# A change to a kernel

A Trainium2 kernel in raw Bass. Each change is traced through the code before it is run; then its result is given, and at the end why.

## The inputs

From the reference program:

~~~python
D_MODEL = 1024
BATCH = 1
SEQ = 1024
DEPTH = 1
CHUNK = 64
Q_BLOCK = 2 * CHUNK
D_MIX = D_MODEL
ATTN_HEADS = 8
HEAD_DIM = 64
D_ATTN = ATTN_HEADS * HEAD_DIM
D_CONV = D_MIX - D_ATTN
CONV_WIDTH = 3
N_EXPERTS = 32
TOP_K = 4
D_EXPERT = D_MODEL
SWIGLU_LIMIT = 7.0
SWIGLU_ALPHA = 1.702
MOE_BLOCK = 128
N_MOD = 6
EPS = 1e-6
SPLITS = (D_ATTN, 2 * D_ATTN, 3 * D_ATTN, 3 * D_ATTN + ATTN_HEADS,
          3 * D_ATTN + ATTN_HEADS + D_CONV, 3 * D_ATTN + ATTN_HEADS + 2 * D_CONV)
D_IN_PROJ = 3 * D_ATTN + ATTN_HEADS + 3 * D_CONV
kernel_name = "hybrid_fox_shortconv_moe_adaln"
_drawn_inputs = setup_inputs
def setup_inputs(seed: int = 0) -> dict:
    key = jax.random.key(seed)
    ks = jax.random.split(key, 20)
    L, D = DEPTH, D_MODEL
    nrm = jax.random.normal
    return {
        "x": nrm(ks[0], (BATCH, SEQ, D), jnp.float32),
        "c": nrm(ks[1], (BATCH, D), jnp.float32),
        "w_ada": nrm(ks[2], (L, D, N_MOD * D), jnp.float32) * (0.5 * D ** -0.5),
        "b_ada": nrm(ks[3], (L, N_MOD * D), jnp.float32) * 0.01,
        "norm1_w": 1.0 + 0.1 * nrm(ks[4], (L, D), jnp.float32),
        "w_in": nrm(ks[5], (L, D, D_IN_PROJ), jnp.float32) * D ** -0.5,
        "b_forget": 3.0 + 0.5 * nrm(ks[6], (L, ATTN_HEADS), jnp.float32),
        "q_norm_w": 1.0 + 0.1 * nrm(ks[7], (L, HEAD_DIM), jnp.float32),
        "k_norm_w": 1.0 + 0.1 * nrm(ks[8], (L, HEAD_DIM), jnp.float32),
        "conv_w": nrm(ks[9], (L, CONV_WIDTH, D_CONV), jnp.float32) * CONV_WIDTH ** -0.5,
        "attn_out_norm_w": 1.0 + 0.1 * nrm(ks[10], (L, D_ATTN), jnp.float32),
        "conv_out_norm_w": 1.0 + 0.1 * nrm(ks[11], (L, D_CONV), jnp.float32),
        "w_out": nrm(ks[12], (L, D_MIX, D), jnp.float32) * D_MIX ** -0.5,
        "norm2_w": 1.0 + 0.1 * nrm(ks[13], (L, D), jnp.float32),
        "w_router": nrm(ks[14], (L, D, N_EXPERTS), jnp.float32) * D ** -0.5,
        "b_router": nrm(ks[15], (L, N_EXPERTS), jnp.float32) * 0.01,
        "w_gate_up": nrm(ks[16], (L, N_EXPERTS, D, 2 * D_EXPERT), jnp.float32) * D ** -0.5,
        "b_gate_up": nrm(ks[17], (L, N_EXPERTS, 2 * D_EXPERT), jnp.float32) * 0.01,
        "w_down": nrm(ks[18], (L, N_EXPERTS, D_EXPERT, D), jnp.float32) * D_EXPERT ** -0.5,
        "b_down": nrm(ks[19], (L, N_EXPERTS, D), jnp.float32) * 0.01,
    }
def setup_inputs(seed=0):
    import zlib
    import numpy as np
    out = dict(_drawn_inputs(seed))
    spreads = {}
    factors = {'b_ada': 3.027,
     'q_norm_w': 3.563,
     'k_norm_w': 3.945,
     'b_router': 6.101,
     'b_gate_up': 29.273,
     'b_down': 35.677}
    for name, (base, spread) in spreads.items():
        noise = np.random.default_rng([zlib.crc32(name.encode()), seed]).standard_normal(out[name].shape)
        drawn = base * np.exp(spread * noise) if base else spread * noise
        out[name] = __import__('jax').numpy.asarray(drawn.astype(out[name].dtype))
    for name, factor in factors.items():
        out[name] = (out[name] * factor).astype(out[name].dtype)
    return out
~~~

## The kernel

This version passes the check below. Parts that the changes do not touch are left out, as marked.

~~~python
import math
from contextlib import ExitStack
import concourse.bass as bass
from concourse import mybir
ALU = mybir.AluOpType
ACT = mybir.ActivationFunctionType
AX_X = mybir.AxisListType.X
F32 = mybir.dt.float32
F32R = mybir.dt.float32r
BF16 = mybir.dt.bfloat16
I32 = mybir.dt.int32
U32 = mybir.dt.uint32
P = 128
EPS = 1e-6
NEG = -(2.0 ** 100)
class Chain:
    def __init__(self, eng, sem, start=0):
        self.eng, self.sem, self.start, self.n = eng, sem, start, 0
    def link(self, ins):
        ins.then_inc(self.sem, 1)
        self.n += 1
        self.eng.wait_ge(self.sem, self.start + self.n)
class Shared:
    def semaphores(self, nc):
        self.held = []
        def sem(name):
            self.held.append(nc.alloc_semaphore(name=name))
            return self.held[-1]
        self.idle = sem(f"idle{nc.next_id()}")
        return sem
    def settle(self, eng):
        eng.sem_inc(self.idle, 1)
# ... lines 33 to 39 stand in the diff
    s.H, s.HD = a["b_forget"].shape[1], a["q_norm_w"].shape[1]
    s.DA, s.DC = s.H * s.HD, a["conv_w"].shape[2]
    s.CT = s.DC // P
    s.E, s.TOPK = a["w_gate_up"].shape[1], 4
    s.GB = 256
    s.HALF = 512
    assert s.T == s.D == 1024 and s.DA == s.DC == 512 and s.HD == 64 and s.E == 32
    def sb(name, shape, dt, stack=ctx):
        return stack.enter_context(nc.sbuf_tensor(name, shape, dt))
    s.sb = sb
    dram = lambda name, shape, dt: nc.dram_tensor(name, shape, dt).ap()
    s.q_d = dram("q_d", [2, s.DA, s.T], F32)
    s.k_d = dram("k_d", [2, s.DA, s.T], F32)
# ... lines 53 to 60 stand in the diff
    s.eps = sb("eps", [P, 1], F32)
    s.ones_row = sb("ones_row", [1, P], F32)
    s.ones_all = sb("ones_all", [P, P], F32)
    s.csilu = sb("csilu", [P, s.KT], F32)
    s.topw_all = sb("topw_all", [P, s.NT, s.TOPK], F32)
    s.table = sb("table", [1, 2, s.E + 1], I32)
    s.gate2 = sb("gate2", [P, s.D], F32)
    s.mask = sb("mask", [P, P], F32R)
    s.ident_r = sb("ident_r", [P, P], F32R)
    s.psum = ctx.enter_context(nc.psum_tensor("psum", [P, 8, 512], F32))
    return s
def project_block(nc, s, a):
    T, D, NT, KT, CT, H, HD, HALF = s.T, s.D, s.NT, s.KT, s.CT, s.H, s.HD, s.HALF
    SW = 256
    PIECE = 2
    NP = KT // PIECE
    psum = s.psum
    DA, DC = s.DA, s.DC
    NADA = 2 * D // SW
    f0 = 3 * DA
    g0 = f0 + H
    slabs = []
    for base, kind in ((0, "q"), (DA, "k")):
        slabs += [(kind, base + j * SW, SW, j * SW // P) for j in range(DA // SW)]
    slabs += [("v", 2 * DA + j * SW, SW, j) for j in range(DA // SW)]
    slabs += [("f", f0, P, 0)]
    for j in range(DC // SW):
# ... lines 88 to 100 left out
    with ExitStack() as ctx:
        def sb(name, shape, dt, stack=ctx):
            return stack.enter_context(nc.sbuf_tensor(name, shape, dt))
        sem = s.semaphores(nc)
# ... lines 105 to 129 left out
        nolist = sb("a_nolist", [P, s.E * T // P, 3], I32)
        with ExitStack() as early:
            xin = sb("a_xin", [P, NT, D], F32, early)
# ... lines 133 to 182 left out
        with nc.Block() as block:
            @block.sync
            def _(sp):
                sp.dma_start(cT[:, :], a["c"].rearrange("a (k p) -> p (a k)", p=P)).then_inc(c_in, 16)
                for r in range(NADA):
                    if r >= 2:
                        sp.wait_ge(ada_mm, r - 1)
                    sp.dma_start(raw[r % 2][:, :, :],
                                 a["w_ada"][0].rearrange("(k p) n -> p k n", p=P)[:, :, r * SW:(r + 1) * SW]
                                 ).then_inc(ada_in[r % 2], 16)
                for j, (_, col, w, _) in enumerate(slabs):
                    if j < 2:
                        sp.wait_ge(ada_mm, NADA - 1 + j)
                    else:
                        sp.wait_ge(wlo_ok, NP * (j - 1))
                    sp.dma_start(raw[j % 2][:, :, 0:w],
                                 a["w_in"][0].rearrange("(k p) n -> p k n", p=P)[:, :, col:col + w]
                                 ).then_inc(slab_in[j % 2], 16)
            @block.gpsimd
            def _(pool):
                own = Chain(pool, pool_own)
                own.link(nc.gpsimd.memset(s.ident[:, :], 0.0))
                own.link(nc.gpsimd.affine_select(out=s.ident[:, :], in_=s.ident[:, :], compare_op=ALU.not_equal,
                                                 fill=1.0, base=0, pattern=[[-1, P]], channel_multiplier=1))
                own.link(nc.gpsimd.memset(headmean[:, :], 0.0))
                for h in range(2):
# ... lines 209 to 218 stand in the diff
                pool.sem_inc(consts, 1)
                pool.dma_start(s.list_d.rearrange("(p n) a -> p n a", p=P), nolist[:, :, :]).then_inc(nolist_st, 16)
                for k, n in enumerate(qk_units):
                    if k >= 2:
                        pool.wait_ge(ms_mm, k - 1)
                    pool.wait_ge(ev_act, evacuated(n)[1])
                    nc.gpsimd.tensor_tensor(sq[k % 2][:, :], qraw[k % 2][:, :], qraw[k % 2][:, :],
                                            ALU.mult).then_inc(sq_ok, 1)
                    if k >= 2:
                        store_q(pool, k - 2)
                store_q(pool, NQK - 2)
                store_q(pool, NQK - 1)
                for m, n in enumerate(v_units):
                    j, _, _, i, t0 = units[n]
                    pool.wait_ge(ev_dve, evacuated(n)[1])
                    g = SW // HD
                    pool.dma_start(s.v_d[i * P:(i + 1) * P, t0 * g:(t0 + 1) * g, :, :], vst[m % 2][:, :, :, :].bitcast(F32)
                                   ).then_inc(v_st[m % 2], 16)
                pool.wait_ge(hT_mm, 16)
                own.link(nc.gpsimd.memset(pone[:, :], 1.0))
                own.link(nc.gpsimd.memset(mone[:, :], -1.0))
                for i in range(2):
                    own.link(nc.gpsimd.memset(ucv[i][:, 0:2], 0.0))
                pool.sem_inc(consts, 1)
                pool.wait_ge(ext_ok, 2)
                for r, (qs, ks) in enumerate(((chi, mone), (clo, mone), (pone, chi), (pone, clo))):
# ... lines 245 to 260 left out
            def _(act):
# ... lines 262 to 266 left out
                loads = [(n1w[:, :], col(a["norm1_w"], P)), (bf[:, :], col(a["b_forget"], H)),
                         (cnw[:, :], col(a["conv_out_norm_w"], P)), (brow[:, :], a["b_ada"][0:1, 0:2 * D])]
# ... lines 269 to 276 left out
                for i in range(NT):
# ... lines 278 to 282 left out
                    if i % 4 == 3:
                        act.wait_ge(squares, i + 1)
                        act.wait_ge(consts, 1)
                        nc.scalar.activation(rs[:, i - 3:i + 1], ss[:, i - 3:i + 1], ACT.Sqrt, bias=s.eps[:, :],
                                             scale=1.0 / D).then_inc(xrs_ok, 1)
# ... lines 288 to 348 left out
            def _(dve):
                own = Chain(dve, dve_own)
                dve.wait_ge(csilu_e, 1)
                own.link(nc.vector.tensor_scalar(ce[:, KT:2 * KT], ce[:, 0:KT], 1.0, None, ALU.add))
# ... lines 353 to 363 left out
                for r in range(NADA):
# ... lines 365 to 367 left out
                    nc.vector.tensor_tensor(mod_row[r % 2][:, :], psum[0:1, r % 4, 0:SW],
                                            brow[:, r * SW:(r + 1) * SW], ALU.add).then_inc(modrow_ok, 1)
# ... lines 370 to 372 left out
                nc.vector.scalar_tensor_tensor(gain1[:, :], psum[:, 4, KT:2 * KT], 1.0, n1w[:, :],
                                               ALU.add, ALU.mult).then_inc(mod_ok, 1)
# ... lines 375 to 388 left out
                for u in range(2):
                    for kt in range(KT):
# ... lines 391 to 394 left out
                        nc.vector.tensor_scalar(h32[n % 2][:, :], psum[:, 5 + n % 3, :], gain1[:, kt:kt + 1],
                                                shift1[:, kt:kt + 1], ALU.mult, ALU.add).then_inc(h32_ok, 1)
# ... lines 397 to 410 left out
                for n, (j, kind, ct, h, tile) in enumerate(units):
# ... lines 412 to 424 left out
                    elif kind == "f":
# ... lines 426 to 428 left out
                        nc.vector.tensor_scalar(fz[:, :], src[0:H, :], bf[:, 0:1], None, ALU.add).then_inc(fz_ok, 1)
# ... lines 430 to 438 left out
                        own.link(nc.vector.tensor_tensor_scan(cum[:, part], pone[:, part], fz[:, :], first,
                                                              ALU.mult, ALU.add))
                        dve.sem_inc(fl_ok, 1)
                        dve.sem_inc(ev_dve, 1)
# ... lines 443 to 446 left out
                    elif kind == "u":
# ... lines 448 to 450 left out
                        dve.sem_inc(ev_dve, 1)
                        if h:
# ... lines 453 to 455 left out
                            for tap in (1, 2):
                                own.link(nc.vector.scalar_tensor_tensor(s.convn[:, tile, :], uc[:, tap:tap + T],
                                                                        cvw[:, tap, tile:tile + 1], s.convn[:, tile, :],
                                                                        ALU.mult, ALU.add))
                    elif kind == "gb":
                        dve.wait_ge(unit_mm, n + 1)
                        own.link(nc.vector.tensor_tensor(s.convn[:, tile, part], src, s.convn[:, tile, part], ALU.mult))
                        dve.sem_inc(ev_dve, 1)
                        dve.sem_inc(ylast, 1)
# ... lines 465 to 527 left out
def attention_block(nc, s, a):
    T, D, NT, KT, H, HD = s.T, s.D, s.NT, s.KT, s.H, s.HD
# ... lines 530 to 537 left out
    NPIECE = 4 * D // PW * KT
# ... lines 539 to 559 left out
    ring = []
# ... lines 561 to 566 left out
    with ExitStack() as ctx:
        def sb(name, shape, dt):
            return ctx.enter_context(nc.sbuf_tensor(name, shape, dt))
        sem = s.semaphores(nc)
# ... lines 571 to 597 left out
        with nc.Block() as block:
# ... lines 599 to 623 left out
            def _(pool):
# ... lines 625 to 627 left out
                nc.gpsimd.affine_select(out=mask32[:, :], in_=mask32[:, :], compare_op=ALU.is_ge, fill=-NEG, base=0,
                                        pattern=[[-1, P]], channel_multiplier=1).then_inc(mask_ok, 1)
                own.link(nc.gpsimd.memset(s.modacc[:, :], 0.0))
                pool.dma_start(s.modacc[0:1, :], a["b_ada"][0:1, 2 * D:6 * D]).then_inc(bada_in, 16)
                def fetch(r):
                    k, at = r % KT, 2 * D + r // KT * PW
# ... lines 634 to 637 left out
                for r in range(NPIECE):
# ... lines 639 to 643 left out
                    own.link(nc.gpsimd.tensor_tensor(s.modacc[:, cols], s.modacc[:, cols], wp[r % 2][:, :], ALU.add))
# ... lines 645 to 789 left out
def mixer_block(nc, s, a):
    T, D, NT, KT, CT, E, K4 = s.T, s.D, s.NT, s.KT, s.CT, s.E, s.TOPK
    psum = s.psum
    SL = 512
    NS = D // SL
    PIECE = 2
    NP = KT // PIECE
    with ExitStack() as ctx:
        def sb(name, shape, dt):
            return ctx.enter_context(nc.sbuf_tensor(name, shape, dt))
        sem = s.semaphores(nc)
# ... lines 801 to 803 left out
        gate1 = sb("c_gate1", [P, D], F32)
        awbc = sb("c_awbc", [P, s.DA], F32)
        n2bc = sb("c_n2bc", [P, D], F32)
        gain2, shift2 = sb("c_gain2", [P, D], F32), sb("c_shift2", [P, D], F32)
        wr = sb("c_wr", [P, KT, E], F32)
        brbc = sb("c_brbc", [P, E], F32)
        xt = [sb(f"c_xt{i}", [P, D], F32) for i in range(2)]
# ... lines 811 to 815 left out
        xn2 = [sb(f"c_xn2_{i}", [P, D], F32) for i in range(2)]
        h2T = [sb(f"c_h2T{i}", [P, KT, P], F32) for i in range(2)]
        dump, adump = sb("c_dump", [P, D], F32), sb("c_adump", [P, s.DA], F32)
# ... lines 819 to 839 left out
        x1_st, xn_st = [sem(f"c_x1_st{i}") for i in range(2)], [sem(f"c_xn_st{i}") for i in range(2)]
# ... lines 841 to 860 left out
        with nc.Block() as block:
            @block.sync
            def _(sp):
                for dst, src in ((n2bc[:, :], a["norm2_w"].broadcast_to([P, D])),
# ... lines 865 to 872 left out
                def step(t, b):
# ... lines 874 to 876 left out
                    if past(i, 2):
                        sp.wait_ge(xn2_ok, i - 1)
                        s.settle(sp)
                        sp.wait_ge(x1_st[b], 8 * (i - b))
                    sp.dma_start(xt[b][:, :], a["x"][0, bass.ds(i * P, P), :]).then_inc(x_in[b], 16)
# ... lines 882 to 888 left out
                sp.dma_start(s.topw_d[0:T * K4, :].rearrange("(t p r) a -> p t (r a)", p=P, r=K4),
# ... lines 890 to 893 left out
            def _(pool):
# ... lines 895 to 897 left out
                own.link(nc.gpsimd.affine_select(out=tri32, in_=tri32, compare_op=ALU.is_gt, fill=0.0, base=0,
                                                 pattern=[[1, P]], channel_multiplier=-1))
# ... lines 900 to 902 left out
                own.link(nc.gpsimd.iota(hotpos[:, 0, :].bitcast(I32), pattern=[[1, E]], base=0, channel_multiplier=0))
                own.link(nc.gpsimd.tensor_copy(iota_e[:, :], hotpos[:, 0, :].bitcast(I32)))
                own.link(nc.gpsimd.iota(hotpos[:, 1, 0:NT].bitcast(I32), pattern=[[P, NT]], base=0, channel_multiplier=1))
                own.link(nc.gpsimd.tensor_copy(tokf[:, :], hotpos[:, 1, 0:NT].bitcast(I32)))
                pool.sem_inc(consts, 1)
                def step(t, b):
# ... lines 909 to 912 left out
                    s.settle(pool)
                    for r in range(K4):
                        pool.indirect_dma_start(
                            out=s.list_d[:, :], out_offset=bass.IndirectOffsetOnAxis(ap=slot[b][r][:, :], axis=0),
                            in_=entry[b][r][:, :], in_offset=None).then_inc(list_st[b], 16)
# ... lines 918 to 921 left out
            def _(act):
# ... lines 923 to 925 left out
                    for q in range(NP):
                        part = slice(PIECE * q, PIECE * (q + 1))
                        nc.scalar.activation(whi[j][:, part, :], wraw[:, part, :], ACT.Copy).then_inc(whi_ok, 1)
                split(0)
                for g, dst in enumerate((gate1, s.gate2, shift2)):
                    act.wait_ge(bc_mm, g + 1)
                    nc.scalar.activation(dst[:, :], psum[:, 2 * g:2 * g + 2, :].rearrange("p b n -> p (b n)"),
                                         ACT.Copy).then_inc(bc_ok, 1)
                split(1)
                def mean_square(i, b):
                    if past(i, 1):
                        act.wait_ge(assq, i)
                    nc.scalar.activation(adump[:, :], s.attn[:, bass.ds(i, 1), :].rearrange("p a n -> p (a n)"),
                                         ACT.Square, accum_out=st[b][:, 0:1]).then_inc(assq, 1)
                    act.wait_ge(assq, i + 1)
                    nc.scalar.activation(st[b][:, 1:2], st[b][:, 0:1], ACT.Sqrt, bias=s.eps[:, :],
                                         scale=1.0 / s.DA).then_inc(ars_ok, 1)
                    nc.scalar.activation(cthi[b][:, :, :], s.convn[:, :, bass.ds(i * P, P)], ACT.Copy).then_inc(athi_ok, 1)
                def attention_hi(i, b):
                    act.wait_ge(at_mm, i + 1)
                    nc.scalar.activation(athi[b][:, :], psum[:, 4, :], ACT.Copy).then_inc(athi_ok, 1)
                def h2(i, b):
                    act.wait_ge(xn2_ok, i + 1)
                    act.dma_start(s.xn_d[bass.ds(i * P, P), :], xn2[b][:, :]).then_inc(xn_st[b], 16)
                    act.wait_ge(h2_mm, i + 1)
                    nc.scalar.activation(h2T[b][:, :, :].rearrange("p k n -> p (k n)"),
# ... lines 952 to 958 stand in the diff
                    act.wait_ge(ssq2, i + 1)
                    nc.scalar.activation(st[b][:, 4:5], st[b][:, 3:4], ACT.Sqrt, bias=s.eps[:, :],
                                         scale=1.0 / D).then_inc(xrs_ok, 1)
                def step(t, b):
                    if there(t + 1):
                        mean_square(t + 1, 1 - b)
                        attention_hi(t + 1, 1 - b)
                    if there(t - 1):
                        h2(t - 1, 1 - b)
                    if there(t):
                        x1_square(t, b)
                act.wait_ge(gain_ok, 1)
                act.wait_ge(consts, 1)
                steps(act, step)
                act.wait_ge(slot_ok, NT)
                nc.scalar.activation(s.topw_all[:, :, :], s.topw_all[:, :, :], ACT.Exp).then_inc(tope_ok, 1)
                for b in range(2):
                    act.wait_ge(x1_st[b], 16 * NT // 2)
                    act.wait_ge(xn_st[b], 16 * NT // 2)
            @block.vector
            def _(dve):
                for j in range(NS):
                    for q in range(NP):
                        part = slice(PIECE * q, PIECE * (q + 1))
                        dve.wait_ge(whi_ok, NP * j + q + 1)
                        nc.vector.tensor_tensor(wlo[j][:, part, :], wraw[:, part, :],
                                                whi[j][:, part, :].bitcast(F32), ALU.subtract).then_inc(wlo_ok, 1)
                    if j == 0:
# ... lines 987 to 989 left out
                        nc.vector.scalar_tensor_tensor(gain2[:, :], psum[:, 6:8, :].rearrange("p b n -> p (b n)"), 1.0,
                                                       n2bc[:, :], ALU.add, ALU.mult).then_inc(gain_ok, 1)
                dve.wait_ge(bc_ok, 3)
                dve.wait_ge(gain_ok, 1)
                def attention_norm(i, b):
# ... lines 995 to 998 left out
                    nc.vector.scalar_tensor_tensor(an[b][:, :], s.attn[:, bass.ds(i, 1), :].rearrange("p a n -> p (a n)"),
                                                   row[:, 2:3], awbc[:, :], ALU.mult, ALU.mult).then_inc(an_ok, 1)
                    dve.wait_ge(athi_ok, 2 * i + 1)
                    nc.vector.tensor_tensor(ctlo[b][:, :, :], s.convn[:, :, bass.ds(i * P, P)],
# ... lines 1003 to 1007 left out
                def residual(i, b):
# ... lines 1009 to 1015 left out
                    nc.vector.tensor_tensor(xt[b][:, :], xn2[b][:, :], xt[b][:, :], ALU.add).then_inc(x1_ok, 1)
                def norm2(i, b):
# ... lines 1018 to 1021 left out
                    own.link(nc.vector.scalar_tensor_tensor(xn2[b][:, :], xt[b][:, :], row[:, 5:6], gain2[:, :],
                                                            ALU.mult, ALU.mult))
                    nc.vector.tensor_tensor(xn2[b][:, :], xn2[b][:, :], shift2[:, :], ALU.add).then_inc(xn2_ok, 1)
                def choose(i, b):
                    own = Chain(dve, choose_own, CHOOSE * i)
                    dve.wait_ge(lg_mm, i + 1)
                    own.link(nc.vector.tensor_tensor(lg[:, :], psum[:, 7, 0:E], brbc[:, :], ALU.add))
                    s.settle(dve)
                    own.link(nc.vector.max(top[:, :], lg[:, :]))
                    s.settle(dve)
                    own.link(nc.vector.max_index(topi[:, :], top[:, :], lg[:, :]))
                    own.link(nc.vector.tensor_copy(topf[:, :], topi[:, 0:K4]))
                    nc.vector.tensor_scalar(s.topw_all[:, bass.ds(i, 1), :].rearrange("p a r -> p (a r)"),
# ... lines 1035 to 1038 left out
                    nc.vector.tensor_tensor(hotpos[:, 0, :], hot[:, 0, :], hot[:, 1, :], ALU.add)
                    own.link(nc.vector.tensor_tensor(hotpos[:, 1, :], hot[:, 2, :], hot[:, 3, :], ALU.add))
                    nc.vector.tensor_tensor(sel[b][:, :], hotpos[:, 0, :], hotpos[:, 1, :], ALU.add).then_inc(sel_ok, 1)
                    assert own.n == CHOOSE
                def place(i, b):
# ... lines 1044 to 1046 left out
                    nc.vector.tensor_tensor(sel_before[:, :], sel_before[:, :], sel[b][:, :], ALU.add)
# ... lines 1048 to 1050 left out
                    own.link(nc.vector.tensor_reduce(slotf[:, 0:K4], hotpos[:, :, :], AX_X, ALU.add))
                    own.link(nc.vector.scalar_tensor_tensor(slotf[:, K4:2 * K4], topf[:, :], float(T), slotf[:, 0:K4],
                                                            ALU.mult, ALU.add))
                    if not isinstance(i, int):
                        s.settle(dve)
                        with dve.If(i > 1):
                            dve.wait_ge(list_st[b], 8 * K4 * (i - b))
                            s.settle(dve)
                    elif i > 1:
                        dve.wait_ge(list_st[b], 8 * K4 * (i - b))
                        s.settle(dve)
                    for r in range(K4):
                        nc.vector.tensor_copy(slot[b][r][:, :], slotf[:, K4 + r:K4 + r + 1])
                        nc.vector.tensor_copy(entry[b][r][:, 0:1], tokf[:, bass.ds(i, 1)])
                        nc.vector.tensor_copy(entry[b][r][:, 1:2], tokf[:, bass.ds(i, 1)])
                        ins = nc.vector.tensor_scalar(entry[b][r][:, 2:3], tokf[:, bass.ds(i, 1)], float(K4), float(r),
                                                      ALU.mult, ALU.add)
                    own.link(ins)
                    dve.sem_inc(slot_ok, 1)
# ... lines 1070 to 1085 left out
                own.link(nc.vector.tensor_reduce(topsum[:, 0:NT], s.topw_all[:, :, :], AX_X, ALU.add))
# ... lines 1087 to 1090 left out
                dve.sem_inc(topw_ok, 1)
# ... lines 1092 to 1096 left out
                for g in range(1, T // s.GB):
                    own.link(nc.vector.tensor_scalar(more, n, float(g * s.GB), None, ALU.is_gt))
                    own.link(nc.vector.tensor_tensor(groups, groups, more, ALU.add))
                own.link(nc.vector.tensor_tensor_scan(ends, ones_e, groups, 0.0, ALU.mult, ALU.add))
# ... lines 1101 to 1104 left out
            def _(pe):
                for g, at in enumerate((0, 3 * D, D, 2 * D)):
# ... lines 1107 to 1171 left out
def expert_block(nc, s, a, out):
    T, D, KT, E = s.T, s.D, s.KT, s.E
# ... lines 1174 to 1176 left out
    GU, DN = 2 * F // SL, D // SL
# ... lines 1178 to 1184 left out
    assert GU == 4 and DN == 2 and NH % NRAW == 0 and NH % NW == 0 and F == D
    with ExitStack() as ctx:
        def sb(name, shape, dt):
            return ctx.enter_context(nc.sbuf_tensor(name, shape, dt))
        sem = s.semaphores(nc)
        ring = sb("d_raw", [P, (NRAW - 2) * KH, SL], F32)
        raw = [s.slab[:, 0:KH, :], s.slab[:, KH:KT, :]] + [ring[:, i * KH:(i + 1) * KH, :] for i in range(NRAW - 2)]
        braw = ring[:, 2 * KH:, :].rearrange("p k n -> p (k n)")[:, 0:2 * F + D]
        whi = [sb(f"d_whi{i}", [P, KH, SL], F32R) for i in range(NW)]
        wlo = [sb(f"d_wlo{i}", [P, KH, SL], F32R) for i in range(NW)]
        xg = [sb(f"d_xg{b}", [P, D], F32) for b in range(2)]
        entry = [sb(f"d_entry{b}", [P, 3], I32) for b in range(2)]
        roww = [sb(f"d_roww{b}", [P, 1], F32) for b in range(2)]
        rowt = [sb(f"d_rowt{b}", [P, 1], F32) for b in range(2)]
        dest = [sb(f"d_dest{b}", [P, 1], I32) for b in range(2)]
        dest_next = [sb(f"d_dest_next{b}", [P, 1], I32) for b in range(2)]
        two = sb("d_two", [1, 1], I32)
        spare = sb("d_spare", [P, 1], F32)
        xthi = [sb(f"d_xthi{b}", [P, KT, P], F32R) for b in range(2)]
        xtlo = [sb(f"d_xtlo{b}", [P, KT, P], F32R) for b in range(2)]
        athi = [sb(f"d_athi{b}", [P, KT, P], F32R) for b in range(2)]
        atlo = [sb(f"d_atlo{b}", [P, KT, P], F32R) for b in range(2)]
        sg = [sb(f"d_sg{b}", [P, SL], F32) for b in range(2)]
        glu = [sb(f"d_glu{b}", [P, SL], F32) for b in range(2)]
        up = [sb(f"d_up{b}", [P, SL], F32) for b in range(2)]
        act_t = [sb(f"d_act{b}", [P, SL], F32) for b in range(2)]
        yst = [sb(f"d_yst{b}", [P, D], F32) for b in range(2)]
        bhl = sb("d_bhl", [P, 2 * F + D], F32R)
        rowe = sb("d_rowe", [P, P], F32)
        rowi = sb("d_rowi", [P, P], I32)
        colf, coli = sb("d_colf", [P, E], F32), sb("d_coli", [P, E], I32)
        pick = sb("d_pick", [P, P], F32R)
        raw_in = [sem(f"d_raw_in{i}") for i in range(NRAW)]
        b_in, consts, pool_own = sem("d_b_in"), sem("d_consts"), sem("d_pool_own")
        bup_ok, bhi_ok, bhl_ok, pick_ok, pick_free = (sem("d_" + n) for n in (
            "bup_ok", "bhi_ok", "bhl_ok", "pick_ok", "pick_free"))
# ... lines 1221 to 1227 stand in the diff
        at_mm, athi_ok, at_ok, dn_mm, y_ok = (sem("d_" + n) for n in ("at_mm", "athi_ok", "at_ok", "dn_mm", "y_ok"))
        def counted(n, q):
            return not (HALVES[n][1] == 1 and q == 1)
        def consumed(n, q):
            return sum(counted(m, r) for m in range(n + 1) for r in range(2) if (m, r) <= (n, q))
        PER_GROUP = consumed(NH - 1, 1)
        RAW_CRED, UP_CRED, Y_CRED, DN_CRED = 2 * NRAW, 4, 2 * DN, 2 * DN
        ST_CRED = 16
        W_CRED = PER_GROUP - consumed(NH - NW - 1, 1)
        def wait_for_slot(eng, g, n, q):
            was, at = (g, n - NW) if n >= NW else (g - 1, n - NW + NH)
            j = HALVES[at][0]
            if counted(at, q):
                eng.wait_ge(w_free, W_CRED + PER_GROUP * was + consumed(at, q))
            elif j < GU:
                eng.wait_ge(gu_mm, 2 * GU * was + 2 * (j + 1))
            else:
                eng.wait_ge(dn_mm, DN_CRED + 2 * DN * was + 2 * (j - GU + 1))
        def groups(eng, body, wants_two=True):
            with eng.Fori(0, E) as e:
                gs = eng.value_load(s.table[0:1, 0, bass.ds(e, 1)], min_val=0, max_val=2 * E)
                ge = eng.value_load(s.table[0:1, 0, bass.ds(e + 1, 1)], min_val=1, max_val=2 * E)
                n = eng.value_load(s.table[0:1, 1, bass.ds(e, 1)], min_val=0, max_val=T)
                with eng.Fori(gs, ge) as g:
                    if not wants_two:
                        body(e, gs, g, 1)
# ... lines 1254 to 1267 left out
        with nc.Block() as block:
            @block.sync
            def _(sp):
# ... lines 1271 to 1274 left out
                def load(e, g, n):
                    j, h = HALVES[n]
                    vacated(g, n)
                    if j < GU:
                        at = (j % 2) * F + (j // 2) * SL
                        src = gu[bass.ds(e, 1), h, :, :, at:at + SL]
                    else:
                        at = (j - GU) * SL
                        src = dn[bass.ds(e, 1), h, :, :, at:at + SL]
                    sp.dma_start(raw[n % NRAW], src.rearrange("e p k n -> (e p) k n")).then_inc(raw_in[n % NRAW], 16)
                for rows in (slice(0, E), slice(E, 2 * E)):
                    sp.dma_start(braw[rows, 0:2 * F], a["b_gate_up"][0]).then_inc(b_in, 16)
                    sp.dma_start(braw[rows, 2 * F:], a["b_down"][0]).then_inc(b_in, 16)
                def body(e, gs, g, blocks):
                    with sp.If(g > 0):
                        for n in range(4):
                            load(e, g, n)
                    for n in range(4, NH):
                        load(e, g, n)
                sp.sem_inc(wlo_ok, RAW_CRED)
                for i in range(2):
                    sp.sem_inc(raw_in[i], 16)
                sp.wait_ge(xg_in[0], 16)
                load(0, 0, 2)
                load(0, 0, 3)
                sp.wait_ge(bhl_ok, 1)
                groups(sp, body, wants_two=False)
                g = total(sp)
# ... lines 1303 to 1311 stand in the diff
                for b in range(2):
# ... lines 1313 to 1320 stand in the diff
                def gather(b, g, real):
                    pool.wait_ge(entry_in[b], 16 * (g + 1))
                    s.settle(pool)
                    if real:
                        pool.indirect_dma_start(out=xg[b][:, :], out_offset=None, in_=s.xn_d[:, :],
                                                in_offset=bass.IndirectOffsetOnAxis(ap=entry[b][:, 0:1], axis=0)
                                                ).then_inc(xg_in[b], 16)
                    else:
                        pool.dma_start(xg[b][:, 0:1], s.xn_d[0:P, 0:1]).then_inc(xg_in[b], 16)
                def weigh(b):
                    pool.indirect_dma_start(out=rowt[b][:, :], out_offset=None, in_=s.topw_d[:, :],
                                            in_offset=bass.IndirectOffsetOnAxis(ap=entry[b][:, 2:3], axis=0)
                                            ).then_inc(roww_in[b], 16)
# ... lines 1334 to 1343 stand in the diff
                    with pool.If(has_two > 0):
                        scatter(1)
                    with pool.Else():
                        pool.dma_start(spare[:, :], s.xn_d[0:P, 0:1]).then_inc(y_st[1], 16)
                def stored(g):
                    for b in range(2):
                        pool.wait_ge(y_st[b], ST_CRED + 16 * g)
                    s.settle(pool)
                def aim(own):
                    for b in range(2):
                        own.link(nc.gpsimd.tensor_copy(dest[b][:, :], dest_next[b][:, :]))
                        s.settle(pool)
                def setup():
                    own.link(nc.gpsimd.memset(rowi[:, :], -1))
                    own.link(nc.gpsimd.iota(rowi[0:E, :], pattern=[[0, P]], base=0, channel_multiplier=1))
                    own.link(nc.gpsimd.iota(rowi[E:2 * E, :], pattern=[[0, P]], base=0, channel_multiplier=1))
                    own.link(nc.gpsimd.tensor_copy(rowe[:, :], rowi[:, :]))
                    own.link(nc.gpsimd.iota(coli[:, :], pattern=[[1, E]], base=0, channel_multiplier=0))
                    own.link(nc.gpsimd.tensor_copy(colf[:, :], coli[:, :]))
                    own.link(nc.gpsimd.memset(braw[2 * E:, :], 0.0))
                    pool.sem_inc(consts, 1)
                    for b in range(2):
                        pool.wait_ge(y_st[b], ST_CRED)
                setup()
                start = own.n
                LINKS = 7
                def body(e, gs, g, blocks):
# ... lines 1371 to 1374 left out
                    aim(own)
                    for b in range(2):
                        gather(b, g, b < blocks)
                    for b in range(2):
                        weigh(b)
                    for b in range(2):
                        own.link(nc.gpsimd.tensor_copy(dest_next[b][:, :], entry[b][:, 1:2]))
                        s.settle(pool)
                    store(g)
                    own.link(nc.gpsimd.memset(two[:, :], blocks - 1))
                    for b in range(2):
                        pool.wait_ge(roww_in[b], 16 * (g + 1))
                        s.settle(pool)
                        own.link(nc.gpsimd.tensor_copy(roww[b][:, :], rowt[b][:, :]))
                        s.settle(pool)
                    pool.sem_inc(roww_ok, 1)
                    for b in range(2):
                        pool.wait_ge(xg_in[b], 16 * (g + 1))
                        pool.wait_ge(xt_mm[b], 2 * (g + 1))
                        s.settle(pool)
                    assert own.n == LINKS
                groups(pool, body)
                g = total(pool)
                pool.dma_start(xg[0][:, 0:1], s.xn_d[0:P, 0:1]).then_inc(xg_in[0], 16)
                stored(g)
                aim(Chain(pool, pool_own, start + LINKS * g))
# ... lines 1401 to 1408 stand in the diff
                    act.wait_ge(raw_in[n % NRAW], 32 * g + 16 * (n // NRAW) + 16)
                    for q in range(2):
                        part = slice(2 * q, 2 * q + 2)
                        wait_for_slot(act, g, n, q)
                        nc.scalar.activation(whi[n % NW][:, part, :], raw[n % NRAW][:, part, :],
                                             ACT.Copy).then_inc(whi_ok, 1)
                def xt(b, count):
                    for h in range(2):
                        act.wait_ge(xt_mm[b], 2 * (count - 1) + h + 1)
                        nc.scalar.activation(xthi[b][:, KH * h:KH * (h + 1), :].rearrange("p k n -> p (k n)"),
                                             psum[:, 6 + h, :], ACT.Copy).then_inc(xthi_ok[b], 1)
                def sigmoid(g, i, b, sh):
                    act.wait_ge(gu_mm, 2 * GU * g + 2 * (2 * i) + (b + 1) * sh)
                    nc.scalar.activation(sg[b][:, :], psum[:, 2 * ((2 * i) % 3) + b, :], ACT.Sigmoid,
                                         scale=ALPHA).then_inc(sg_ok, sh)
                def turned(g, i, b, sh):
                    act.wait_ge(at_mm, pair_count(g, i, b, sh))
                    nc.scalar.activation(athi[b][:, 4 * i:4 * i + 4, :].rearrange("p k n -> p (k n)"),
                                         psum[:, 6 + b, :], ACT.Copy).then_inc(athi_ok, sh)
                def body(e, gs, g, blocks):
                    sh = 2 // blocks
                    if blocks == 2:
                        xt(1, g + 1)
                    else:
                        act.sem_inc(xthi_ok[1], 2)
                    for n in range(NH):
# ... lines 1435 to 1443 left out
                        if n == 10:
                            xt(0, g + 2)
# ... lines 1446 to 1450 left out
                act.sem_inc(y_ok, Y_CRED)
# ... lines 1452 to 1456 left out
                xt(0, 1)
# ... lines 1458 to 1460 left out
            def _(dve):
# ... lines 1462 to 1494 left out
                def output(g, jd, b, sh):
                    dve.wait_ge(dn_mm, DN_CRED + 2 * DN * g + 2 * jd + (b + 1) * sh)
                    dve.wait_ge(y_st[b], ST_CRED + 16 * (g + 1))
                    dve.wait_ge(roww_ok, g + 1)
                    cols = slice(jd * SL, (jd + 1) * SL)
                    nc.vector.scalar_tensor_tensor(yst[b][:, cols], psum[:, 2 * ((GU + jd) % 3) + b, :],
                                                   roww[b][:, 0:1], s.gate2[:, cols], ALU.mult,
                                                   ALU.mult).then_inc(y_ok, sh)
                def body(e, gs, g, blocks):
                    sh = 2 // blocks
                    dve.wait_ge(pick_free, g + 1)
                    nc.vector.tensor_scalar(pick[:, :], rowe[:, :], colf[:, bass.ds(e, 1)], None,
# ... lines 1507 to 1509 left out
                    else:
                        dve.sem_inc(xt_ok[1], 2)
# ... lines 1512 to 1537 left out
                dve.sem_inc(up_ok, UP_CRED)
                dve.wait_ge(b_in, 16 * 4)
                nc.vector.tensor_scalar(braw[0:2 * E, F:2 * F], braw[0:2 * E, F:2 * F], 1.0, None,
                                        ALU.add).then_inc(bup_ok, 1)
# ... lines 1542 to 1551 left out
            def _(pe):
                pe.sem_inc(w_free, W_CRED)
                pe.sem_inc(dn_mm, DN_CRED)
                pe.sem_inc(pick_free, 1)
                def xt(b, count):
                    pe.wait_ge(xg_in[b], 16 * count)
                    for k in range(KT):
                        mm = nc.tensor.transpose(psum[:, 6 + k // KH, (k % KH) * P:(k % KH + 1) * P],
                                                 xg[b][:, k * P:(k + 1) * P], s.ident[:, :])
# ... lines 1561 to 1611 left out
                        mm.then_inc(gu_mm if j < GU else dn_mm, sh)
                def body(e, gs, g, blocks):
                    sh = 2 // blocks
                    if blocks == 2:
                        pe.wait_ge(xt_ok[0], 2 * (g + 1))
                        xt(1, g + 1)
                    else:
                        pe.sem_inc(xt_mm[1], 2)
                    for b in range(blocks):
                        half(g, 0, b, sh, blocks)
                        half(g, 1, b, sh, blocks)
                    for n in range(2, NH):
                        if n == 6:
                            for b in range(blocks):
                                turn(g, 0, b, sh)
                        if n == 9:
                            for b in range(blocks):
                                turn(g, 1, b, sh)
                        if n == 10:
                            pe.wait_ge(at_ok, 4 * g + 4)
                            xt(0, g + 2)
                        for b in range(blocks):
                            half(g, n, b, sh, blocks)
                xt(0, 1)
                pe.wait_ge(bhl_ok, 1)
                groups(pe, body)
# ... lines 1638 to 1644 stand in the diff
            project_block(nc, s, arrays)
            s.release(nc)
            s.attn = s.sb("attn", [P, s.NT, s.DA], F32, mixer)
            s.modacc = s.sb("modacc", [P, 4 * s.D], F32, mixer)
            attention_block(nc, s, arrays)
            s.release(nc)
            mixer_block(nc, s, arrays)
            s.release(nc)
        expert_block(nc, s, arrays, out)
_INS = ['x', 'c', 'w_ada', 'b_ada', 'norm1_w', 'w_in', 'b_forget', 'q_norm_w', 'k_norm_w', 'conv_w',
        'attn_out_norm_w', 'conv_out_norm_w', 'w_out', 'norm2_w', 'w_router', 'b_router',
        'w_gate_up', 'b_gate_up', 'w_down', 'b_down']
_OUTS = [((1, 1024, 1024), 'float32')]
def kernel(**inputs):
    import numpy as _np
    import concourse.bacc as _bacc
    from concourse import mybir as _mybir
    from concourse.bass_utils import run_bass_kernel_spmd as _run
    nc = _bacc.Bacc("TRN2", target_bir_lowering=False, num_devices=1)
    arrays, args = {}, {}
    for name in _INS:
        v = _np.ascontiguousarray(inputs[name])
        arrays[f"in_{name}_dram"] = v
        args[name] = nc.dram_tensor(f"in_{name}_dram", v.shape, _mybir.dt.from_np(v.dtype), kind="ExternalInput").ap()
    (shape, dtype), = _OUTS
    out = nc.dram_tensor("out_0_dram", shape, _mybir.dt.from_np(_np.dtype(dtype)), kind="ExternalOutput").ap()
    build(nc, args, out)
    r = _run(nc, [arrays], core_ids=[0])
    return r.results[0]["out_0_dram"]
~~~

## The check

Each version is built for the chip and then run in the instruction-level simulator with its race detector on. The run must end, and the outputs must be finite and agree with the reference within bounds. A version can fail by a data race, a semaphore race, a deadlock, NaN or inf, wrong values, a read of memory that it has not written, or a refusal by the build. The simulator fills memory that was never written with NaN and refuses most reads of bytes that still belong to an earlier tile.

## Change 1, to the kernel above

~~~diff
--- before.py
+++ after.py
@@ -33,7 +33,7 @@
     def release(self, nc):
         nc.clear_and_free_semaphores(self.held)
         nc.all_engine_barrier()
-def shared(nc, ctx, a):
+def shared(nc, ctx, a, out):
     s = Shared()
     s.T, s.D = a["x"].shape[1], a["x"].shape[2]
     s.NT, s.KT = s.T // P, s.D // P
@@ -53,8 +53,8 @@
     s.v_d = dram("v_d", [s.T, s.H, 2, s.HD], F32)
     s.extq_d = dram("extq_d", [s.H, 4, s.T], F32)
     s.extk_d = dram("extk_d", [s.H, 4, s.T], F32)
-    s.acc_d = dram("acc_d", [s.T + P, s.D], F32)
-    s.topw_d = dram("topw_d", [s.T * s.TOPK + P, 1], F32)
+    s.out = out[0, :, :]
+    s.topw_d = dram("topw_d", [s.T * s.TOPK, 1], F32)
     s.xn_d = dram("xn_d", [s.T, s.D], F32)
     s.list_d = dram("list_d", [s.E * s.T, 3], I32)
     s.ident = sb("ident", [P, P], F32)
@@ -209,10 +209,8 @@
                     own.link(nc.gpsimd.memset(headmean[64 * h:64 * h + 64, 64 * h:64 * h + 64], 1.0 / s.HD))
                 own.link(nc.gpsimd.memset(chanmean[:, :], 1.0 / DC))
                 own.link(nc.gpsimd.memset(nolist[:, :, :], 0))
-                for c, base in ((1, T), (2, s.TOPK * T)):
-                    own.link(nc.gpsimd.iota(nolist[:, :, c:c + 1].rearrange("p (a n) c -> p a (n c)", n=P),
-                                            pattern=[[0, s.E * T // P // P], [1, P]], base=base,
-                                            channel_multiplier=0))
+                own.link(nc.gpsimd.iota(nolist[:, :, 1:2].rearrange("p (a n) c -> p a (n c)", n=P),
+                                        pattern=[[0, s.E * T // P // P], [1, P]], base=T, channel_multiplier=0))
                 own.link(nc.gpsimd.memset(s.ones_row[:, :], 1.0))
                 own.link(nc.gpsimd.memset(s.ones_all[:, :], 1.0))
                 own.link(nc.gpsimd.memset(s.eps[:, :], EPS))
@@ -952,7 +950,7 @@
                                          psum[:, 5:7, :].rearrange("p b n -> p (b n)"), ACT.Copy).then_inc(h2_ok, 1)
                 def x1_square(i, b):
                     act.wait_ge(x1_ok, i + 1)
-                    act.dma_start(s.acc_d[bass.ds(i * P, P), :], xt[b][:, :]).then_inc(x1_st[b], 16)
+                    act.dma_start(s.out[bass.ds(i * P, P), :], xt[b][:, :]).then_inc(x1_st[b], 16)
                     if past(i, 1):
                         act.wait_ge(ssq2, i)
                     nc.scalar.activation(dump[:, :], xt[b][:, :], ACT.Square, accum_out=st[b][:, 3:4]).then_inc(ssq2, 1)
@@ -1221,7 +1219,6 @@
         entry_in, xg_in, roww_in = ([sem(f"d_{n}{b}") for b in range(2)] for n in ("entry_in", "xg_in", "roww_in"))
         y_st = [sem(f"d_y_st{b}") for b in range(2)]
         roww_ok = sem("d_roww_ok")
-        added, out_st = sem("d_added"), sem("d_out_st")
         whi_ok, wlo_ok, w_free = sem("d_whi_ok"), sem("d_wlo_ok"), sem("d_w_free")
         xt_mm, xthi_ok, xt_ok = ([sem(f"d_{n}{b}") for b in range(2)] for n in ("xt_mm", "xthi_ok", "xt_ok"))
         gu_mm, sg_ok, glu_ok, up_ok, act_ok = (sem("d_" + n) for n in ("gu_mm", "sg_ok", "glu_ok", "up_ok", "act_ok"))
@@ -1303,9 +1300,6 @@
                 for n in range(LEAD):
                     vacated(g, n)
                     sp.sem_inc(raw_in[n], 16)
-                sp.wait_ge(added, 1)
-                sp.dma_start(out[0, :, :], s.acc_d[0:T, :]).then_inc(out_st, 16)
-                sp.wait_ge(out_st, 16)
             @block.gpsimd
             def _(pool):
                 own = Chain(pool, pool_own)
@@ -1313,8 +1307,8 @@
                     own.link(nc.gpsimd.iota(dest_next[b][:, :], pattern=[[0, 1]], base=T, channel_multiplier=1))
                 own.link(nc.gpsimd.memset(yst[0][:, :], 0.0))
                 own.link(nc.gpsimd.memset(two[:, :], 0))
-                pool.dma_start(s.acc_d[T:T + P, :], yst[0][:, :]).then_inc(y_st[0], ST_CRED)
-                pool.dma_start(s.topw_d[T * s.TOPK:, :], yst[0][:, 0:1]).then_inc(y_st[1], ST_CRED)
+                for b in range(2):
+                    pool.dma_start(xg[b][:, 0:1], s.xn_d[0:P, 0:1]).then_inc(y_st[b], ST_CRED)
                 def fetch(b, e, gs, g):
                     at = slot_row(pool, e, gs, g, b)
                     pool.dma_start(entry[b][:, :], s.list_d[bass.ds(at, P), :]).then_inc(entry_in[b], 16)
@@ -1334,10 +1328,10 @@
                 def store(g):
                     pool.wait_ge(y_ok, Y_CRED + 2 * DN * g)
                     def scatter(b):
-                        pool.indirect_dma_start(out=s.acc_d[:, :],
+                        pool.indirect_dma_start(out=s.out,
                                                 out_offset=bass.IndirectOffsetOnAxis(ap=dest[b][:, :], axis=0),
-                                                in_=yst[b][:, :], in_offset=None, compute_op=ALU.add
-                                                ).then_inc(y_st[b], 16)
+                                                in_=yst[b][:, :], in_offset=None, compute_op=ALU.add,
+                                                bounds_check=T - 1, oob_is_err=False).then_inc(y_st[b], 16)
                     s.settle(pool)
                     scatter(0)
                     has_two = pool.value_load(two[0:1, 0:1], min_val=0, max_val=1)
@@ -1401,8 +1395,6 @@
                 store(g)
                 stored(g + 1)
                 pool.wait_ge(xg_in[0], 16 * g + 16)
-                s.settle(pool)
-                pool.sem_inc(added, 1)
             @block.scalar
             def _(act):
                 def split(g, n):
@@ -1638,7 +1630,7 @@
 def build(nc, arrays, out):
     with ExitStack() as ctx:
         ctx.enter_context(nc.allow_non_contiguous_dma(reason="vectors of up to 4 KB, turned to columns"))
-        s = shared(nc, ctx, arrays)
+        s = shared(nc, ctx, arrays, out)
         s.slab = s.sb("slab", [P, s.KT, s.HALF], F32)
         with ExitStack() as mixer:
             s.convn = s.sb("convn", [P, s.CT, s.T], F32, mixer)
~~~

### Trace

1. Hunks in order.
- `shared` takes `out`.
- `s.acc_d` [1152, 1024] goes and `s.out = out[0, :, :]` [1024, 1024] comes. `topw_d` shrinks from 4224 to 4096 rows.
- `nolist` column 2 keeps its memset 0 instead of an iota from 4096. Column 1 keeps the iota from 1024.
- `x1_square` stores into `s.out`.
- Semaphores `added` and `out_st` go, with the final SP copy.
- The two credit DMAs on `y_st[b]` now copy `xn_d[0:P, 0:1]` into `xg[b][:, 0:1]`.
- The scatter targets `s.out` with `bounds_check=T - 1, oob_is_err=False`.
- The last pool settle and `sem_inc(added, 1)` go.
- `build` passes `out`.

2. Does any use of a removed name survive? The printed lines show no other `acc_d`, `added` or `out_st`. `a_in`-style arrays and `out` both come from `nc.dram_tensor(...).ap()`, so `out[0, :, :]` is the same kind of object as `a["x"][0, ...]`. The signature and the call in `build` match with four arguments.

3. Who initialises `s.out` before accumulation? `act.dma_start(s.out[bass.ds(i * P, P), :], xt[b][:, :])` runs for i = 0..7: rows 0-127, a middle trip i = 4 rows 512-639, and last 896-1023. All 1024 rows are written. The end of the ACT stream waits `x1_st[b]` at 16 * 8 // 2 = 64, which is four stores per parity, each adding 16. Then `s.release` does the all-engine barrier before `expert_block`. The accumulate reads landed x1.

4. Is the padding in list column 2 still valid? It was 4096 + n, pointing at zero rows; now it is 0. `weigh` gathers `topw_d[0]`. The mixer writes `s.topw_d[0:T * K4, :]`, which is 4096 rows and now the whole tensor, so row 0 exists. Real entries hold K4 * t + r, at most 4 * 1023 + 3 = 4095, which is in range. A repeated source index is only a repeated read. The weight of a padding row is now a real finite weight, not zero, so its product in `yst` is nonzero. Everything then rests on those rows not being added.

5. Which destinations do padding rows carry? Column 1 is iota base 1024 over n = 0..127, so 1024..1151. `dest_next` is copied from `entry[b][:, 1:2]`, then `dest` by `aim`. With a bound of 1023 all of them exceed it, while real tokens 0..1023 stay at or below it. The bound is the last legal row, so no off-by-one: token 1023 is kept and 1024 is dropped. `oob_is_err=False` asks for a drop instead of an error. The Trainium skill does not say how the bound is encoded, so that meaning rests on the argument names.

6. Can a scatter repeat an index? The Trainium skill's DMA page says repeated destination indices in one accumulating scatter lose additions. Within one expert each token appears once, and the padding rows are distinct and dropped. Two blocks of one group belong to the same expert and carry disjoint tokens, so `scatter(0)` and `scatter(1)` in flight together touch different rows. Across groups, `stored` waits `y_st[b]` at 16 + 16g; the call inside the body lies in left-out lines that the diff does not touch.

7. First group by hand. `dest_next[b]` is 1024 + p, then `aim` puts it in `dest`. `store(0)` waits `y_ok` at `Y_CRED`, granted by ACT's `sem_inc`. `scatter(0)` reads `yst[0]`, which `memset(yst[0][:, :], 0.0)` still writes; the memset was not removed. All 128 rows are out of bounds, so nothing lands. `two` is 0, so the Else branch runs its small DMA and `yst[1]`, never memset, is not read. Both `y_st` reach 32. Does an entirely dropped scatter still increment? SWDGE posts all 16 engine increments whatever the shape, by the same page; for dropped descriptors the skill does not say, and this remains a small risk.

8. What of the new credit DMAs? Each reads `xn_d[0:P, 0:1]`, written in the mixer and waited through `xn_st[b]` at 64 before the barrier. Each writes `xg[b][:, 0:1]`, 128 x 4 bytes on both sides, fp32 to fp32. Next writer of `xg[b]` is `gather(b, 0, ...)`. Could the two overlap? `setup()` ends with `pool.wait_ge(y_st[b], ST_CRED)` for both b, so the credits have landed at 16 before the body begins. PE's first read waits `xg_in[0]` at 16, which the credit does not raise; only the gather does. No early reader.

9. Did the old credit DMAs order anything else? They read `yst[0]`, and DVE's first `output` write waits `y_st[b]` at 16 + 16 = 32, reached only after the first scatter or Else DMA. That order is still there. The value of `ST_CRED` is 16, one DMA each, as before.

10. The tail. With g groups, `store(g)` issues the last scatters, then `stored(g + 1)` waits both `y_st` at 16 + 16(g + 1). The counts: credit 16, plus g + 1 stores of 16. Equal, so the output is complete when pool leaves. `pool.wait_ge(xg_in[0], 16 * g + 16)` covers the last dummy load. SP formerly waited `added`; that wait went with its increment, so nothing is left hanging. The removed settle only bumps `idle`, and `stored` still settles after its waits.

11. Is `s.out` legal as an indirect target? It is DRAM, offset 0, two dims, row pitch 1024 elements, issued from GpSimd as accumulation requires. Its underlying tensor is [1, 1024, 1024], unlike `acc_d`. Would the builder take the row pitch from the view or from the tensor? With the view it is 1024 elements; with the tensor's trailing dims it would be a million. No printed line decides it, and the natural reading is the view.

12. Weighing. No race, missing increment or unwritten read is found. The riskiest new access is the bounded accumulating scatter straight into `s.out`. Its padding is closed by `base=T` against `bounds_check=T - 1`, and its seed by the `x1_st` waits before the release. Residual doubt sits on the builder's treatment of the three-dimensional tensor's view and of dropped rows; a failure there would be wrong values or a refusal. The forecast is a pass.

Verdict before the run: it passes the check (chance of passing: 82 in 100).

### Result

The version passed the check. It also gave the right result on a Trainium2 chip.

## Why change 1 passed

A near version failed with a data race:

~~~text
RaceCondition: Single-core race (core 0)
WRITE(d_spare) without proper synchronization with prior op WRITE(d_spare) that updates d_y_st0 to 16, but this WRITE only waited on d_y_st0 >= 0 since its last clear or decrement (120 increments before that are not counted). Both are SDMA packets (numbered per (queue, engine) ring, over the whole run, in the order their producers registered them): prior is packets on SWDGE queue 0 (qPoolDynamic) engines 0,1,2,3,4,5,6,7,8,9,10,11,12,13,14,15 (#106 on engine 0); current is packets on SWDGE queue 0 (qPoolDynamic) engines 0,1,2,3,4,5,6,7,8,9,10,11,12,13,14,15 (#107 on engine 0): same ring (engine [cut]
[cut]
~~~

From that version to this one:

~~~diff
--- before.py
+++ after.py
@@ -1309,5 +1309,5 @@
                 own.link(nc.gpsimd.memset(two[:, :], 0))
                 for b in range(2):
-                    pool.dma_start(spare[:, :], s.xn_d[0:P, 0:1]).then_inc(y_st[b], ST_CRED)
+                    pool.dma_start(xg[b][:, 0:1], s.xn_d[0:P, 0:1]).then_inc(y_st[b], ST_CRED)
                 def fetch(b, e, gs, g):
                     at = slot_row(pool, e, gs, g, b)
~~~

The easiest place to break is the pair of credit DMAs, `pool.dma_start(xg[b][:, 0:1], s.xn_d[0:P, 0:1]).then_inc(y_st[b], ST_CRED)`. The loop issues both with no wait between them. The DMA page of the Trainium skill says that two DMAs on one queue are not ordered in completion; only the full semaphore increment shows that data has landed. The two destinations must therefore be different memory, and `xg[b]` selects one of two separate tensors, `d_xg0` and `d_xg1`.

The near version wrote `spare[:, :]` in both trips. Its message names exactly that: a WRITE of `d_spare` against the prior WRITE of `d_spare` that brings `d_y_st0` to 16, while the second "only waited on d_y_st0 >= 0", both on the same SWDGE ring. The only differing line is the destination.

Reusing `xg[b]` brings its own hazard with the first gather. `setup()` closes it by `pool.wait_ge(y_st[b], ST_CRED)` for both b before any group runs. The later write of `spare` in the Else branch of `store` also comes after those waits.

The accumulation into `s.out` holds because x1 fills all 1024 rows and ACT waits `x1_st[b]` at 64 before the release. Padding targets 1024 to 1151 lie above `bounds_check=T - 1`.

The trace in hindsight. The forecast was right. Step 8 decided the riskiest place, but only in part. It closed each credit DMA against the later gather by `pool.wait_ge(y_st[b], ST_CRED)`. It did not ask whether the two credits collide with each other, which is the near version's fault; its words "Each writes `xg[b][:, 0:1]`" hold the answer unused. Step 8's "only the gather does" holds for PE's first read, which waits for 16, but not for the whole run: the tail `pool.dma_start(xg[0][:, 0:1], ...)` also increments `xg_in[0]`. It comes after the groups, so the conclusion stands.

The open doubts of steps 5, 7 and 11, on the bound, dropped rows and row pitch, are settled for this kernel by the pass and the right result on the chip. Step 6 left the in-body call of `stored` to left-out lines; step 5 rested the drop on argument names.

To carry over. When dummy DMAs are added only to raise semaphores, check their destinations against each other as well as against later users: two issued back to back on one queue need separate memory or a completion wait between them.
